# Two conditioned transformer blocks with attention, feed-forward and product-key expert layers

A Trainium2 kernel in Tile, and a series of changes to it. Each change is traced through the code, then its result is given.

The kernel keeps 256 tokens of width 1024 in SBUF and multiplies by most of its weights in float32r, splitting each operand into a high and a low part and accumulating three products in PSUM. Conditioning vectors pass through SiLU and are turned into scale, shift and gain columns by the generators `ada_pe` and `ada`, which the main code resumes a step at a time through `next(first)`, `pump` and `drain`. The key/value prologue resumes `ada_pe` directly; the attention loop then runs 22 staggered iterations in which scores, softmax, transposes, value products and output projections of different heads overlap. Most weights arrive through `_Weights`, which loads and splits a few tiles ahead of their use. Semaphores follow from the tile accesses in program order, so a value is ready for a reader only if its writer was issued earlier by the Python code.

## The inputs

The reference program's inputs, by name, type and shape:

~~~text
x: float32 [1, 256, 1024]
c: float32 [1, 1024]
rel_bias: float32 [32, 16]
att_w_qkv: float32 [1, 1024, 1536]
att_w_o: float32 [1, 1024, 1024]
att_sink: float32 [1, 16]
ret_w_in: float32 [0, 1024, 6144]
ret_w_o: float32 [0, 2048, 1024]
ret_decay_fwd: float32 [0, 4]
ret_decay_bwd: float32 [0, 4]
ada_w: float32 [1, 1024, 6144]
ada_b: float32 [1, 6144]
mix_norm_pre: float32 [1, 1024]
mix_norm_post: float32 [1, 1024]
ffn_norm_pre: float32 [1, 1024]
ffn_norm_post: float32 [1, 1024]
ffn_w_in: float32 [1, 1024, 5632]
ffn_w_out: float32 [1, 2816, 1024]
c_2: float32 [1, 1024]
ctx_2: float32 [1, 256, 1024]
c_ctx_2: float32 [1024]
ada_w_2: float32 [2, 1024, 6144]
ada_b_2: float32 [2, 6144]
ln_g_2: float32 [2, 2, 1024]
ln_b_2: float32 [2, 2, 1024]
ab_w_in_2: float32 [1, 1024, 4096]
ab_w_out_2: float32 [1, 1536, 1024]
diff_lam_2: float32 [1, 4, 64]
diff_norm_g_2: float32 [1, 128]
sgu_ln_g_2: float32 [1, 512]
sgu_ln_b_2: float32 [1, 512]
sgu_w_2: float32 [1, 4, 128, 128]
sgu_b_2: float32 [1, 4, 128]
pool_w_in_2: float32 [1, 1024, 1024]
pool_w_grp_2: float32 [1, 4, 256, 256]
pool_scale_2: float32 [1, 1024]
pool_w_out_2: float32 [1, 1024, 1024]
peer_wq_2: float32 [2, 1024, 2048]
peer_keys_2: float32 [2, 8, 2, 128, 128]
peer_u_2: float32 [2, 16384, 1024]
peer_v_2: float32 [2, 16384, 1024]
~~~

## The kernel

This version passes the check below. Parts that the changes do not touch are left out, as marked.

~~~python
import math
from contextlib import ExitStack
import numpy as np
import concourse.bass as bass
import concourse.tile as tile
from concourse import mybir
from concourse._compat import with_exitstack
F32 = mybir.dt.float32
F32R = mybir.dt.float32r
F16 = mybir.dt.float16
I32 = mybir.dt.int32
U32 = mybir.dt.uint32
AF = mybir.ActivationFunctionType
OP = mybir.AluOpType
AX = mybir.AxisListType.X
P = 128
D = 1024
KD = 8
NTOK = 256
FFT = 22
EPS = 1e-6
LN_EPS = 1e-5
ALPHA = 4.0 ** 0.25
LAM_INIT = 0.8 - 0.6 * math.exp(-0.3 * 0)
NEG = -3.0e38
GSC = 16384.0
PAIRS = [(a, 16 // (a + 1)) for a in range(16)]
NCAND = sum(n for _, n in PAIRS)
C_MPRE, C_MPOST, C_FPRE, C_FPOST = 0, 8, 16, 24
C_AB1, C_AB2 = 32, 80
C_LNG, C_LNB = 176, 208
C_DNG, C_SGUB, C_PSC = 240, 241, 245
C_CC = 253
NCOLS = C_CC + 8
K_ID, K_REV, K_COS, K_SIN, K_CAND = 0, 128, 256, 384, 512
NK = 512 + 64
LOOK = 2
class _Weights:
    def __init__(self, plan, load, split):
        self.plan, self.load, self.split = plan, load, split
        self.raw, self.parts = {}, {}
        self.loaded = self.done = self.used = 0
    def load_to(self, n):
        while self.loaded < min(n, len(self.plan)):
            self.raw[self.loaded] = self.load(self.plan[self.loaded][1])
            self.loaded += 1
    def split_to(self, n):
        while self.done < min(n, len(self.plan)):
# ... lines 49 to 52 left out
            self.load_to(self.done + LOOK)
    def ahead(self, n):
        self.split_to(self.used + n)
    def use(self, key, look=LOOK):
        assert self.plan[self.used][0] == key, (self.plan[self.used][0], key)
        self.split_to(self.used + 1 + look)
        w = self.parts.pop(self.used)
        self.used += 1
        return w
# ... lines 62 to 77 left out
        def u(a, b):
            return [(("u", li, e), t["u"][li, e], None) for e in range(a, b)]
        def v(a, b):
            return [(("v", li, e), t["v"][li, e], BIG[e % 2] if e >= P - TAIL else None) for e in range(a, b)]
        p += u(0, 112) + v(0, 16) + u(112, 128) + v(16, 128)
    return p
TAIL = 4
NEXT = 3
O_TAIL = 2
BIG = ("big", "big")
AB_PUMPS = (1,) * 7 + (0,)
KEEP = 2
ADA_AT = 36
AB_ORDER = (2, 0, 6, 7, 3, 4, 5, 1)
AB_OUT_ORDER = (8, 9, 10, 11, 0, 1, 2, 3, 4, 5, 6, 7)
Q_POOL = (9, 12, 15)
Q_ORDER = ((8,), (9, 0), (10, 1), (11, 2), (12, 3), (13, 4), (14, 5), (15, 6, 7), ())
G_STEP = 1.4
@with_exitstack
def tile_two_blocks(ctx: ExitStack, tc: tile.TileContext, t: dict, taps=None):
# ... lines 98 to 100 left out
    const = ctx.enter_context(tc.tile_pool(name="const", bufs=1))
    p_t4 = ctx.enter_context(tc.tile_pool(name="t4", bufs=4))
    p_raw = ctx.enter_context(tc.tile_pool(name="raw", bufs=5))
    p_hi = ctx.enter_context(tc.tile_pool(name="hi", bufs=3))
    p_lo = ctx.enter_context(tc.tile_pool(name="lo", bufs=3))
    p_h = ctx.enter_context(tc.tile_pool(name="hT", bufs=1))
    p_big = ctx.enter_context(tc.tile_pool(name="big", bufs=7))
    p_s1 = ctx.enter_context(tc.tile_pool(name="s1", bufs=5))
    p_sm = ctx.enter_context(tc.tile_pool(name="sm", bufs=16))
    p_c8 = ctx.enter_context(tc.tile_pool(name="c8", bufs=6))
    p_pk = ctx.enter_context(tc.tile_pool(name="pk", bufs=1))
    ps_mm = ctx.enter_context(tc.tile_pool(name="mm", bufs=8, space=bass.MemoryType.PSUM))
    p_dr = ctx.enter_context(tc.tile_pool(name="dr", bufs=1, space=bass.MemoryType.DRAM))
# ... lines 114 to 116 left out
    def tap(name, src, view=None):
        if name in taps:
            dma(out=taps[name] if view is None else view(taps[name]), in_=src)
    def tap_acc(name, acc):
        if name in taps:
            for i in range(4):
                y = s1(512)
                vec.tensor_copy(out=y, in_=acc[i])
                tap(name, y, lambda a, i=i: a[i // 2 * P:i // 2 * P + P, i % 2 * 512:i % 2 * 512 + 512])
    def mm(shape):
        n = int(np.prod(shape[1:]))
        v = ps_mm.tile([P, 512], F32, tag="mm", name="mm")[:, 0:n]
        return v.rearrange("p (a b) -> p a b", b=shape[2]) if len(shape) == 3 else v
    def t4(n=1024, dt=F32):
        b = p_t4.tile([P, 1024], F32, tag="t4", name="t4")
        return (b if dt == F32 else b.bitcast(dt))[:, 0:n]
    def s1(n=256, dt=F32):
        return p_s1.tile([P, 512], dt, tag="s1", name="s1")[:, 0:n]
    def sm(n):
        return p_sm.tile([P, 16], F32, tag="sm", name="sm")[:, 0:n]
    def c8():
        return p_c8.tile([P, 8], F32, tag="c8", name="c8")
    def big(dt=F32):
        return p_big.tile([P, 4096], dt, tag="big", name="big")
    def big_T(dt, n=16):
        b = big(dt).rearrange("p (k n) -> p k n", n=NTOK)
        return [b[:, i * n:(i + 1) * n, :] for i in range(16 // n)]
    def hT_tiles():
        return (p_h.tile([P, KD, NTOK], F32R, tag="hTh", name="hTh"),
                p_h.tile([P, KD, NTOK], F32R, tag="hTl", name="hTl"))
    def chunks_of(x):
        return [x[:, i // 2, (i % 2) * 512:(i % 2) * 512 + 512] for i in range(4)]
    def load(src):
        r = p_raw.tile([P, 1024], F32, tag="raw", name="raw")
        dma(out=r, in_=src)
        return r
    def hilo(src, hi, lo, eng=None):
        act.activation(out=hi, in_=src, func=AF.Copy)
        (eng or vec).tensor_tensor(out=lo, in0=src, in1=hi.bitcast(F32), op=OP.subtract)
    spare = []
    def split(r, eng):
        if eng and "big" in eng:
            if not spare:
                b = big(F32R).rearrange("p (z c) -> p z c", z=4)
                spare.extend([(b[:, 0], b[:, 1]), (b[:, 2], b[:, 3])])
            hi, lo = spare.pop(0)
        else:
            hi = p_hi.tile([P, 1024], F32R, tag="hi", name="hi")
            lo = p_lo.tile([P, 1024], F32R, tag="lo", name="lo")
        hilo(r, hi, lo, pool if eng and "pool" in eng else vec)
        return hi, lo
    W = _Weights(_plan(t), load, split)
    def mm3(out, parts):
        n = len(parts)
        for i, (sh, sl, mh, ml) in enumerate(parts):
            pe.matmul(out, lhsT=sh, rhs=mh, start=(i == 0), stop=False)
            pe.matmul(out, lhsT=sh, rhs=ml, start=False, stop=False)
            pe.matmul(out, lhsT=sl, rhs=mh, start=False, stop=(i == n - 1))
    def gemm_t(out, w, hT):
        wh, wl = [x.rearrange("p (k c) -> p k c", c=P) for x in w]
        mm3(out, [(wh[:, k, :], wl[:, k, :], hT[0][:, k, :], hT[1][:, k, :]) for k in range(KD)])
    def gemm_n(acc, sT, w, first, last, halves=(0, 1)):
        (sh, sl), (wh, wl) = sT, w
        cs = [slice(c * 512, c * 512 + 512) for c in range(2)]
        for hf in halves:
            o = acc[hf * 2:hf * 2 + 2]
            tk = slice(hf * P, hf * P + P)
            for c in range(2):
                pe.matmul(o[c], lhsT=sh[:, tk], rhs=wh[:, cs[c]], start=first, stop=False)
            for c in range(2):
                pe.matmul(o[c], lhsT=sh[:, tk], rhs=wl[:, cs[c]], start=False, stop=False)
            for c in range(2):
                pe.matmul(o[c], lhsT=sl[:, tk], rhs=wh[:, cs[c]], start=False, stop=last)
    def ramp(left, tail):
        if tail < TAIL:
            return LOOK if left > tail else left
        return min(left + NEXT - 1, LOOK + max(0, tail + 4 - left))
    def gemm_rows(acc, sTs, keys, first=True, pumps=0, tail=2):
        n = len(sTs)
        for k in range(n - tail):
            gemm_n(acc, sTs[k], W.use(keys[k], ramp(n - k, tail)), first and k == 0, False)
            pump(pumps)
        return [(sTs[k], W.use(keys[k], ramp(n - k, tail))) for k in range(n - tail, n)]
    def gemm_tail(acc, tail, hf):
# ... lines 201 to 210 left out
    def fill(budget):
        credit[0] = min(credit[0] + budget, 4.0) if fill_q else 0.0
        while fill_q and credit[0] > 0:
            c, f = fill_q.pop(0)
            f()
            credit[0] -= c
    def fill_all():
        while fill_q:
            fill_q.pop(0)[1]()
    pending = []
    def pump(n):
        while n > 0 and pending:
            try:
                next(pending[0])
                n -= 1
            except StopIteration:
                pending.pop(0)
    def drain():
        pump(10 ** 6)
    mods = [const.tile([P, 48], F32, name=f"mod{i}") for i in range(4)]
    def ada(w, row, mod, bcol, chunks, group=8, loaded=None, also=None):
        chunks = list(chunks)
        nxt = None if loaded else load(w[chunks[0]])
        for i, j in enumerate(chunks):
            if loaded:
                r = loaded[i]
            else:
                r = nxt
                if i + 1 < len(chunks):
                    nxt = load(w[chunks[i + 1]])
            todo = [(r, row, mod)]
            if also:
                todo.insert(0, (also[2], *also[:2]))
            for o, c, m in todo:
                vec.scalar_tensor_tensor(out=o, in0=r, scalar=1.0, in1=c, op0=OP.mult, op1=OP.mult,
                                         accum_out=m[:, j:j + 1])
                if m is not mod:
                    yield
            if j % group == group - 1:
                s = slice(j - group + 1, j + 1)
                for o, c, m in todo:
                    vec.tensor_tensor(out=m[:, s], in0=m[:, s], in1=cols[:, bcol + s.start:bcol + s.stop], op=OP.add)
            yield
    def ada_pe(groups, pieces=None):
        todo = [(g, q) for g in groups for q in range(4)]
        nxt = None if pieces else load(t["ada1n"][todo[0]])
        for i, (g, q) in enumerate(todo):
            if pieces:
                r = pieces[i]
            else:
                r = nxt
                nxt = load(t["ada1n"][todo[i + 1]]) if i + 1 < len(todo) else None
            r = r.rearrange("p (z h n) -> p z h n", z=2, h=2)
            if q == 0:
                b = mm([P, 512])
            for z in range(2):
                c = cols[:, C_CC + 2 * q + z:C_CC + 2 * q + z + 1].to_broadcast([P, 32])
                for h in range(2):
                    o = 64 * z + 32 * h
                    pe.matmul(b[o:o + 32, 0:256], lhsT=c, rhs=r[:, z, h, :], start=q == 0, stop=q == 3)
            if q < 3:
                yield
                continue
            f = s1(256)
            act.activation(out=f, in_=b[:, 0:256], func=AF.Copy)
            yield
            o = b[:, 256:260].rearrange("p (h a) -> p h a", a=2)
            for a in range(2):
                pe.matmul(o[:, :, a], lhsT=f[:, a * P:a * P + P], rhs=strips, start=True, stop=True)
            vec.tensor_tensor(out=mods[0][:, g * 4:g * 4 + 4], in0=b[:, 256:260],
                              in1=cols[:, C_AB1 + g * 4:C_AB1 + g * 4 + 4], op=OP.add)
            yield
    def silu_row(row):
        act.activation(out=row, in_=row, func=AF.Silu)
        return row
    def row_of(col8):
        b = mm([P, P])[0:8, :]
        pe.transpose(b, col8, ident)
        o = s1(P)[0:8, :]
        act.activation(out=o, in_=b, func=AF.Copy)
        d = p_dr.tile([8, P], F32, tag="row", name="row")
        dma(out=d, in_=o)
        return row_dma(d[:, :].rearrange("a b -> (a b)").unsqueeze(0))
    def row_pe(col8):
        out = t4()
        for q in range(2):
            b = mm([P, 4, P])
            for i in range(4):
                pe.matmul(b[:, i, :], lhsT=col8[:, q * 4 + i:q * 4 + i + 1].to_broadcast([P, P]), rhs=ident,
                          start=True, stop=True)
            act.activation(out=out[:, q * 512:q * 512 + 512], in_=b.rearrange("p a b -> p (a b)"), func=AF.Copy)
        return out
    def row_dma(src):
        r = t4()
        dma(out=r, in_=src.partition_broadcast(P))
        return r
    def cmul(a, b):
        o = c8()
        vec.tensor_tensor(out=o, in0=a, in1=b, op=OP.mult)
        return o
# ... lines 311 to 322 left out
    def ln_fold(li, mod):
        o = li * 16
        return fold(mod[:, 32:40], mod[:, 24:32], cols[:, C_LNG + o:C_LNG + o + 8], cols[:, C_LNB + o:C_LNB + o + 8])
    def T_banks(qs=range(4)):
        return {q: mm([P, 2, NTOK]) for q in qs}
    def T_half(bs, src, hf):
        for q, b in bs.items():
            for i in range(2):
                dc = q * 2 + i
                pe.transpose(b[:, i, hf * P:hf * P + P], src[:, hf, dc * P:dc * P + P], ident)
    def T_out(bs, sc, sh, dst, tapname=None, on_vec=(1, 3)):
        for q, b in bs.items():
            f = s1(512).rearrange("p (a b) -> p a b", b=NTOK)
            for i in range(2):
                dc = q * 2 + i
# ... lines 338 to 344 left out
            hilo(f, dst[0][:, q * 2:q * 2 + 2, :], dst[1][:, q * 2:q * 2 + 2, :])
    def T_part(bs, fs, q, hf, sc, sh, dst, e1, e2, e3):
        f, tk = fs[q].rearrange("p (a b) -> p a b", b=NTOK), slice(hf * P, hf * P + P)
        for i in range(2):
            a, o = sc[:, q * 2 + i:q * 2 + i + 1], sh[:, q * 2 + i:q * 2 + i + 1]
            if e1 is act:
                act.activation(out=f[:, i, tk], in_=bs[q][:, i, tk], func=AF.Identity, scale=a, bias=o)
            elif e1:
                e1.tensor_scalar(out=f[:, i, tk], in0=bs[q][:, i, tk], scalar1=a, scalar2=o, op0=OP.mult, op1=OP.add)
        hi, lo = [d[:, 2 * q:2 * q + 2, tk] for d in dst]
        if e2:
            e2.activation(out=hi, in_=f[:, :, tk], func=AF.Copy)
        if e3:
            e3.tensor_tensor(out=lo, in0=f[:, :, tk], in1=hi.bitcast(F32), op=OP.subtract)
    def rsqrt(out, var, eps, mul=1.0):
        n = out.shape[-1]
        v = sm(n)
        vec.tensor_scalar(out=v, in0=var, scalar1=mul, scalar2=eps, op0=OP.mult, op1=OP.add)
        pool.tensor_tensor(out=out, in0=v, in1=mhalf[:, 0:n], op=OP.pow)
    def rms_scale(chunks):
        ss = sm(2)
        for i in range(2):
            act.activation(out=s1(512), in_=chunks[i], func=AF.Square, scale=D ** -0.5, accum_out=ss[:, i:i + 1])
        v = sm(1)
        vec.scalar_tensor_tensor(out=v, in0=ss[:, 0:1], scalar=EPS, in1=ss[:, 1:2], op0=OP.add, op1=OP.add)
        r = sm(1)
        pool.tensor_tensor(out=r, in0=v, in1=mhalf[:, 0:1], op=OP.pow)
        return r
    def rms_mul(src, dst, hf, r):
        c, d = [chunks_of(z)[hf * 2:hf * 2 + 2] for z in (src, dst)]
        act.activation(out=d[0], in_=c[0], func=AF.Copy, scale=r)
        vec.tensor_scalar(out=d[1], in0=c[1], scalar1=r, scalar2=None, op0=OP.mult)
    def rms_half(src, dst, hf):
        rms_mul(src, dst, hf, rms_scale(chunks_of(src)[hf * 2:hf * 2 + 2]))
    def rms_rows(acc, row, hf):
        r = rms_scale(acc[hf * 2:hf * 2 + 2])
        y = [s1(512) for _ in range(2)]
        for i in range(2):
            vec.tensor_tensor(out=y[i], in0=acc[hf * 2 + i], in1=row[:, i * 512:i * 512 + 512], op=OP.mult)
        return y, r
    def rms_residual(yr, X, hf):
        y, r = yr
        for i, x in enumerate(chunks_of(X)[hf * 2:hf * 2 + 2]):
            vec.scalar_tensor_tensor(out=x, in0=y[i], scalar=r, in1=x, op0=OP.mult, op1=OP.add)
    def ln_stats(src):
        n = src.shape[-1]
        k = n // 512
        st_ = p_c8.tile([P, 2, 6], F32, tag="st", name="st")
# ... lines 393 to 399 left out
    def ln_acc(acc, grow, X, i, stats):
        x, c = chunks_of(X)[i], i % 2
        tmp = s1(512)
        vec.tensor_tensor(out=tmp, in0=acc[i], in1=grow[:, c * 512:c * 512 + 512], op=OP.mult)
        vec.scalar_tensor_tensor(out=x, in0=x, scalar=ALPHA, in1=tmp, op0=OP.mult, op1=OP.add)
        vec.bn_stats(out=stats[:, c, :], in_=x)
    def ln_scale(stats):
        mv, r = sm(2), sm(1)
        vec.bn_aggr(out=mv, in_=stats)
        rsqrt(r, mv[:, 1:2], LN_EPS)
        return mv[:, 0:1], r
    def ln_shift(mu, r):
        nb = sm(1)
        vec.scalar_tensor_tensor(out=nb, in0=mu, scalar=-1.0, in1=r, op0=OP.mult, op1=OP.mult)
        return r, nb
    def ln_norm(X, n, i, rn, eng):
        x, o, (r, nb) = chunks_of(X)[i], chunks_of(n)[i], rn
        if eng is act:
            act.activation(out=o, in_=x, func=AF.Identity, scale=r, bias=nb)
        else:
            eng.tensor_scalar(out=o, in0=x, scalar1=r, scalar2=nb, op0=OP.mult, op1=OP.add)
    def new_stats():
        return p_c8.tile([P, 2, 6], F32, tag="st", name="st")
    def T_last(bs, fs, out):
        for q, e in ((0, (act, None, None)), (1, (vec, None, None)), (0, (None, act, vec)), (1, (None, act, None)),
                     (3, (vec, None, None)), (1, (None, None, vec)), (2, (act, act, vec)), (3, (None, act, vec))):
            T_part(bs, fs, q, 1, *out, *e)
    def T_room():
        b = big()
        return [b[:, 512 * q:512 * q + 512] for q in range(4)]
    def ln_last(acc, tail, grow, X, n, lgrow, lbrow, store):
        st_ = [new_stats() for _ in range(2)]
        xc, nn = chunks_of(X), chunks_of(n)
        def aff(i, eng, part):
            row = (lgrow, lbrow)[part][:, i % 2 * 512:i % 2 * 512 + 512]
            eng.tensor_tensor(out=xc[i], in0=(nn, xc)[part][i], in1=row, op=(OP.mult, OP.add)[part])
            if part:
                store(i, xc[i])
        gemm_tail(acc, tail, 0)
# ... lines 439 to 444 left out
        ln_acc(acc, grow, X, 2, st_[1])
        aff(0, pool, 0)
        aff(0, pool, 1)
        aff(1, pool, 0)
        ln_acc(acc, grow, X, 3, st_[1])
        mu, r = ln_scale(st_[1])
        aff(1, pool, 1)
        for i in (2, 3):
            s = slice(i % 2 * 512, i % 2 * 512 + 512)
# ... lines 454 to 458 left out
    def ln_residual(acc, tail, grow, X, n, out, mid=None):
# ... lines 460 to 470 left out
        ln_acc(acc, grow, X, 2, st_[1])
        fs = T_room()
        T_part(bs, fs, 0, 0, *out, act, act, pool)
        ln_acc(acc, grow, X, 3, st_[1])
        q1 = ln_scale(st_[1])
        T_part(bs, fs, 1, 0, *out, act, act, pool)
        T_part(bs, fs, 2, 0, *out, vec, None, None)
        rn = ln_shift(*q1)
        ln_norm(X, n, 3, rn, act)
        ln_norm(X, n, 2, rn, vec)
        T_part(bs, fs, 3, 0, *out, vec, None, None)
        T_part(bs, fs, 2, 0, *out, None, act, pool)
        T_part(bs, fs, 3, 0, *out, None, act, pool)
        if mid:
            mid(0)
        T_half(bs, n, 1)
        T_last(bs, fs, out)
        if mid:
            mid(1)
    def affine(X, n, lgrow, lbrow, engines):
        for i, (xc, nn) in enumerate(zip(chunks_of(X), chunks_of(n))):
            s = slice((i % 2) * 512, (i % 2) * 512 + 512)
            e = engines[i]
            e.tensor_tensor(out=xc, in0=nn, in1=lgrow[:, s], op=OP.mult)
            e.tensor_tensor(out=xc, in0=xc, in1=lbrow[:, s], op=OP.add)
    cols = const.tile([P, NCOLS], F32, name="cols")
    kst = const.tile([P, NK], F32, name="kst")
    xn = big().rearrange("p (z s d) -> p z s d", z=2, s=2)
    X, N = xn[:, 0], xn[:, 1]
    xspill = p_dr.tile([NTOK, D], F32, name="xspill")
    gspill = p_dr.tile([P, NTOK // 8, P, 8], F32, name="gspill")
    crow = t4()
    rb = const.tile([32, 16], F32, name="rb")
    sink = const.tile([P, 16], F32, name="sink")
    oh = t4(512)
    msk = t4(512)
    btab = p_dr.tile([16, 512], F32, name="btab")
    for s in range(2):
        dma(out=X[:, s, :], in_=t["x"][s * P:s * P + P, :])
    dma(out=cols[:, 0:C_AB2], in_=t["cols"][:, 0:C_AB2])
    dma(out=cols[:, C_CC:NCOLS], in_=t["cols"][:, C_CC:NCOLS])
    dma(out=kst[:, 0:256], in_=t["kst"][:, 0:256])
    dma(out=rb, in_=t["rel_bias"])
    dma(out=oh[0:32, :], in_=t["relhot"][0:32, :])
    dma(out=msk[0:16, :], in_=t["relhot"][32:48, :])
    early, kvw = [], big()
    for i, g in enumerate((2, 0, 3, 1)):
        a = big().rearrange("p (c k) -> p c k", c=4)
        for q in range(4):
            dma(out=a[:, q, :], in_=t["ada1n"][g, q])
            early.append(a[:, q, :])
        if i % 2:
            for q in range(i - 1, i + 1):
                dma(out=kvw[:, q * 1024:q * 1024 + 1024], in_=t["att_kv"][q])
    W.load_to(W.used + 2)
    dma(out=sink, in_=t["sink"].partition_broadcast(P))
    dma(out=crow, in_=t["c"].partition_broadcast(P))
    mhalf = const.tile([P, 2], F32, name="mhalf")
    vec.memset(mhalf, -0.5)
    mod1 = mods[0]
    act.activation(out=cols[:, C_CC:NCOLS], in_=cols[:, C_CC:NCOLS], func=AF.Silu)
    ident = kst[:, K_ID:K_ID + P]
    rev = kst[:, K_REV:K_REV + P]
    cosT = kst[:, K_COS:K_COS + P].rearrange("p (s f) -> p s f", s=2)
    sinT = kst[:, K_SIN:K_SIN + P].rearrange("p (s f) -> p s f", s=2)
    cand_c = kst[:, K_CAND:K_CAND + 32]
    strips = const.tile([P, 2], F32, name="strips")
    vec.tensor_tensor(out=strips, in0=ident[:, 0:64:32], in1=ident[:, 64:128:32], op=OP.add)
    first = ada_pe((2, 0, 3, 1), early)
    bs = T_banks()
    b = mm([P, 512])
    pe.matmul(b[0:16, :], lhsT=rb, rhs=oh[0:32, :], start=True, stop=True)
    vec.tensor_tensor(out=msk[0:16, :], in0=b[0:16, :], in1=msk[0:16, :], op=OP.add)
    adma(out=btab, in_=msk[0:16, :])
    for hf in range(2):
        rms_half(X, N, hf)
        T_half(bs, N, hf)
    hT = hT_tiles()
    B2 = big()
    qT = B2[:, 0:2048].rearrange("p (j n) -> p j n", n=NTOK)
    kT = B2[:, 2048:2560].rearrange("p (j n) -> p j n", n=NTOK)
    vR = B2[:, 2560:3072].rearrange("p (s c) -> p s c", c=NTOK)
    kv = B2[:, 3072:4096].rearrange("p (s c) -> p s c", c=512)
    acc = [mm([P, 512]) for _ in range(2)]
    s1c = const.tile([P, 8], F32, name="s1c")
    kvs, fs = {}, {}
    def kv_T(k2):
        fs[k2] = s1(512)
        for hf in range(2):
            T_part(bs, fs, k2, hf, s1c, mod1[:, 0:8], hT, vec if hf else act, act, vec)
    def kv_mm(k2):
        wh, wl = kvs[k2]
        for kk in range(2):
            k = k2 * 2 + kk
            w = slice(kk * 512, kk * 512 + 512)
            for hf in range(2):
                tk = slice(hf * P, hf * P + P)
                pe.matmul(acc[hf], lhsT=hT[0][:, k, tk], rhs=wh[:, w], start=(k == 0), stop=False)
                pe.matmul(acc[hf], lhsT=hT[0][:, k, tk], rhs=wl[:, w], start=False, stop=False)
                pe.matmul(acc[hf], lhsT=hT[1][:, k, tk], rhs=wh[:, w], start=False, stop=(k == 7))
    def ada_steps(n):
        for _ in range(n):
            next(first)
    for part in range(2):
        ada_steps(10 if part == 0 else 7)
        j = part * 4
        vec.scalar_tensor_tensor(out=s1c[:, j:j + 4], in0=mod1[:, 8 + j:12 + j], scalar=1.0,
                                 in1=cols[:, C_MPRE + j:C_MPRE + j + 4], op0=OP.add, op1=OP.mult)
        for k2 in range(part * 2, part * 2 + 2):
            kvs[k2] = split(kvw[:, k2 * 1024:k2 * 1024 + 1024], None)
            kv_T(k2)
        for k2 in range(part * 2, part * 2 + 2):
            if part == 0:
                ada_steps(2 - k2)
            kv_mm(k2)
    silu_row(crow)
    W.ahead(2)
    dma(out=kst[:, 256:], in_=t["kst"][:, 256:])
    dma(out=cols[:, C_AB2:C_CC], in_=t["cols"][:, C_AB2:C_CC])
    biases = [big()[:, 0:8 * 384].rearrange("p (h k) -> p h k", k=384) for _ in range(2)]
    bt = btab[:, :]
    for i in range(2):
        if i:
            W.load_to(W.used + 2)
        dma(out=biases[i], in_=bass.AP(tensor=bt.tensor, offset=bt.offset + 8 * i * 512,
                                       ap=[[1, P], [512, 8], [1, 384]]))
    def q_tile(j):
        b = mm([P, NTOK])
        gemm_t(b, W.use(("q", j), 1), hT)
        act.activation(out=qT[:, j, :], in_=b, func=AF.Copy, scale=0.125)
    for hf in range(2):
        act.activation(out=kv[:, hf, :], in_=acc[hf], func=AF.Copy)
    q_tile(0)
    b = mm([P, 2, NTOK])
    for j in range(2):
        for hf in range(2):
            pe.matmul(b[:, j, (1 - hf) * P:(2 - hf) * P], lhsT=kv[:, hf, j * P:j * P + P], rhs=rev, start=True, stop=True)
    act.activation(out=kT, in_=b, func=AF.Copy)
    b = mm([P, 2, NTOK])
    for hf in range(2):
        pe.matmul(b[:, 1 - hf, :], lhsT=rev, rhs=kv[:, hf, 256:512], start=True, stop=True)
    act.activation(out=vR, in_=b, func=AF.Copy)
    pending.append(ada_pe(range(4, 10)))
    oTh, oTl = big_T(F32R, 8)
    pT_all = big()
    pT_buf = [pT_all[:, 512 * i:512 * i + 512].rearrange("p (s q) -> p s q", q=NTOK) for i in range(8)]
    st = {}
    def a_scores(u):
        j, par = divmod(u, 2)
        kt, g = j // 4, j % 4
        head = (2 * kt + par) * 4 + g
        pr = slice(64 * par, 64 * par + 64)
        sk = sink[:, head:head + 1]
        b = mm([P, 2, NTOK])
        for hf in range(2):
            pe.matmul(b[:, hf, :], lhsT=qT[pr, j, hf * P:hf * P + P], rhs=kT[pr, kt, :], start=True, stop=True)
        lg = s1(512).rearrange("p (s q) -> p s q", q=NTOK)
        for hf in range(2):
            vec.tensor_tensor(out=lg[:, hf, :], in0=b[:, hf, :],
                              in1=biases[head // 8][:, head % 8, P * hf:P * hf + NTOK], op=OP.add)
        m = sm(2)
        vec.tensor_reduce(out=m, in_=lg, axis=AX, op=OP.max)
        nm = sm(2)
        vec.tensor_scalar(out=nm, in0=m, scalar1=sk, scalar2=-1.0, op0=OP.max, op1=OP.mult)
        st["l", u] = lg, nm, sk
    def a_exp(u):
        lg, nm, sk = st.pop(("l", u))
# ... lines 638 to 643 left out
    def a_norm(u):
# ... lines 645 to 648 left out
        vec.tensor_scalar(out=lg[:, 0, :], in0=lg[:, 0, :], scalar1=rc[:, 0:1], scalar2=None, op0=OP.mult)
        act.activation(out=lg[:, 1, :], in_=lg[:, 1, :], func=AF.Copy, scale=rc[:, 1:2])
        st["p", u] = lg
    def a_transpose(u):
        lg = st.pop(("p", u))
        b = mm([P, 2, NTOK])
        for s in range(2):
            for hf in range(2):
                pe.transpose(b[:, s, hf * P:hf * P + P], lg[:, hf, s * P:s * P + P], ident)
        pT = pT_buf[u % 8]
        act.activation(out=pT, in_=b, func=AF.Copy)
        st["t", u] = pT
    def a_values(u):
        j, par = divmod(u, 2)
        pT = st.pop(("t", u))
        if par == 0:
            st["o", j] = mm([P, NTOK])
        o = st["o", j]
        kvh = 2 * (j // 4) + par
        for s in range(2):
            pe.matmul(o[64 * par:64 * par + 64, :], lhsT=vR[:, s, kvh * 64:kvh * 64 + 64], rhs=pT[:, s, :],
                      start=(s == 0), stop=(s == 1))
    def a_out(j):
        hilo(st.pop(("o", j)), oTh[:, j, :], oTl[:, j, :])
    acc_o = []
    def o_tile(k):
        if k == 0:
            acc_o.extend(mm([P, 512]) for _ in range(4))
        gemm_n(acc_o, (oTh[:, k, :], oTl[:, k, :]), W.use(("o", k), 2), k == 0, False)
    for u in range(16 + 6):
        if u == 12:
            prow_c = cmul(mod1[:, 16:24], cols[:, C_MPOST:C_MPOST + 8])
        if 0 <= u - 2 < 16:
            a_norm(u - 2)
        if u < 16:
            a_scores(u)
        if u >= 6 and u % 2 == 0 and (u - 6) // 2 < 8:
            a_out((u - 6) // 2)
        W.ahead(2 if u % 2 else 0)
        pump(1)
        if 0 <= u - 3 < 16:
            a_transpose(u - 3)
        if 0 <= u - 4 < 16:
            a_values(u - 4)
        if u < 16:
            a_exp(u)
        if u % 2 == 0 and u // 2 + 1 < 8:
            q_tile(u // 2 + 1)
        if 16 <= u < 22:
            o_tile(u - 16)
        pump(1)
    acc = acc_o
    prow = row_pe(prow_c)
    tail = gemm_rows(acc, [(oTh[:, k, :], oTl[:, k, :]) for k in range(6, 8)], [("o", k) for k in range(6, 8)], False, tail=O_TAIL)
    gemm_tail(acc, tail, 0)
    y0 = rms_rows(acc, prow, 0)
    drain()
    s2c, b2c = fold(mod1[:, 32:40], mod1[:, 24:32], cols[:, C_FPRE:C_FPRE + 8])
    rms_residual(y0, X, 0)
    gemm_tail(acc, tail, 1)
    y1 = rms_rows(acc, prow, 1)
    rx = rms_scale(chunks_of(X)[0:2])
    rms_residual(y1, X, 1)
    bs = T_banks()
    hT = hT_tiles()
    rms_mul(X, N, 0, rx)
    T_half(bs, N, 0)
    rx = rms_scale(chunks_of(X)[2:4])
    out, fs = (s2c, b2c, hT), T_room()
    T_part(bs, fs, 0, 0, *out, act, act, pool)
    T_part(bs, fs, 2, 0, *out, vec, None, None)
    rms_mul(X, N, 1, rx)
    T_part(bs, fs, 1, 0, *out, act, act, pool)
    T_part(bs, fs, 3, 0, *out, vec, None, None)
    T_part(bs, fs, 2, 0, *out, None, act, pool)
    T_part(bs, fs, 3, 0, *out, None, act, pool)
    T_half(bs, N, 1)
    T_last(bs, fs, out)
    W.ahead(2)
    cT = big_T(F32R, 8)
    CB = big()
# ... lines 730 to 734 left out
    for hf in range(2):
        dma(out=N[:, hf, :], in_=t["ctx"][hf * P:hf * P + P, :])
    mod2, mod3, modc = mods[1], mods[2], mods[3]
    pending.append(ada(t["ada2"][0], crow2, mod2, C_AB2, range(0, 16), also=(ccrow, modc, CB[:, 0:1024])))
    pending.append(ada(t["ada1"], crow, mod1, C_AB1, range(40, 48)))
    pending.append(ada(t["ada2"][0], crow2, mod2, C_AB2, range(16, 40)))
    uh, ul = big_T(F32R)[0], big_T(F32R)[0]
    uh2, ul2 = big_T(F32R, 8)
    uT = [(uh[:, j, :], ul[:, j, :]) if j < 16 else (uh2[:, j - 16, :], ul2[:, j - 16, :]) for j in range(FFT)]
    def ff_post(j, b):
        a = s1()
        act.activation(out=a, in_=b[:, 0, :], func=AF.Silu)
        u = s1()
        vec.tensor_tensor(out=u, in0=a, in1=b[:, 1, :], op=OP.mult)
        hilo(u, uT[j][0], uT[j][1])
    prev = None
    for j in range(FFT):
        b = mm([P, 2, NTOK])
        gemm_t(b[:, 0, :], W.use(("fi", j, 0)), hT)
        if j == 0:
            silu_row(ccrow)
            silu_row(crow2)
        if prev is not None:
            ff_post(*prev)
        pump(2 if j < 16 else 1)
        gemm_t(b[:, 1, :], W.use(("fi", j, 1)), hT)
        prev = (j, b)
# ... lines 762 to 770 left out
    for k in range(FFT - 4):
        if k == FFT - 6:
            prow = row_of(cmul(mod1[:, 40:48], cols[:, C_FPOST:C_FPOST + 8]))
        gemm_n(acc, uT[k], W.use(("fo", k)), k == 0, False)
        pump(k % 2)
    tail = gemm_rows(acc, uT[-4:], [("fo", k) for k in range(FFT - 4, FFT)], False, 0)
    sc, sh = fold(mod2[:, 8:16], mod2[:, 0:8])
    QB = big()
# ... lines 779 to 783 left out
    lam = const.tile([P, 4], F32, name="lam")
    def rope(o, hf):
# ... lines 786 to 790 left out
        r3 = r.rearrange("p (g z f) -> p g z f", z=2, f=32)
        tb = s1(512).rearrange("p (z g f) -> p z g f", z=2, f=32)
        vec.tensor_tensor(out=tb[:, 0], in0=bb, in1=sn, op=OP.mult)
        vec.tensor_tensor(out=tb[:, 1], in0=a, in1=sn, op=OP.mult)
        vec.tensor_tensor(out=r3[:, :, 0, :], in0=a, in1=cs, op=OP.mult)
        vec.tensor_tensor(out=r3[:, :, 1, :], in0=bb, in1=cs, op=OP.mult)
        pool.tensor_tensor(out=r3[:, :, 0, :], in0=r3[:, :, 0, :], in1=tb[:, 0], op=OP.subtract)
        pool.tensor_tensor(out=r3[:, :, 1, :], in0=r3[:, :, 1, :], in1=tb[:, 1], op=OP.add)
        return r
    def nat_T(r, dst):
        b = mm([P, 4, P])
        for i in range(4):
            pe.transpose(b[:, i, :], r[:, i * P:i * P + P], ident)
        act.activation(out=dst, in_=b, func=AF.Copy)
    todo = []
    def do_next():
        if todo:
            todo.pop(0)()
    def ab_evac(gidx, o4):
        q4 = gidx % 2 * 4
        q5 = gidx % 2 * 512
        if gidx < 4:
            dst, off = (qT, 0) if gidx < 2 else (kT, 256)
            rs = {}
            def rot(hf):
                rs[hf] = rope(o4[hf], hf)
            def ctx_copy(hf):
                rs[2 + hf] = t4(512)
                act.activation(out=rs[2 + hf], in_=o4[2 + hf], func=AF.Copy)
            steps = [lambda: rot(0), lambda: rot(1), lambda: nat_T(rs[0], dst[:, q4:q4 + 4, off:off + P]),
                     lambda: nat_T(rs[1], dst[:, q4:q4 + 4, off + P:off + 2 * P])]
# ... lines 822 to 831 left out
    def ab_group(gidx, pumps=0, lead=0):
# ... lines 833 to 836 left out
        csrc = [(cT, i - 2, o4[i]) for i in o4]
        def tile_mm(k2, w, srcs):
            wh, wl = w
            for (s, hf, o) in srcs:
# ... lines 841 to 875 left out
    iota2 = const.tile([P, P, 2], F16, name="iota2")
    cand16 = const.tile([P, 2, 8, 16], F16, name="cand16")
    rank16 = const.tile([P, 16, 16], F16, name="rank16")
    dng = const.tile([P, 1], F32, name="dng")
# ... lines 880 to 974 left out
    def d_mix(u):
        e, rc = st.pop(("m", u))
        vec.scalar_tensor_tensor(out=e[0], in0=e[0], scalar=rc[:, 0:1], in1=e[1], op0=OP.mult, op1=OP.add)
        st["p", u] = e[0]
# ... lines 979 to 994 left out
    def d_squares(h):
        ob = st["o", h]
        ss = sm(2)
        for z in range(2):
            act.activation(out=s1(P), in_=ob[:, z, :], func=AF.Square, accum_out=ss[:, z:z + 1])
        st["q", h] = ss
    def d_rms(h):
        r = sm(2)
        rsqrt(r, st.pop(("q", h)), LN_EPS, 1.0 / P)
        st["r", h] = r
# ... lines 1005 to 1011 left out
    def d_flip(h):
        on = st.pop(("n", h))
        b = st["o", h].rearrange("p a b -> p (a b)")[:, 256:512]
        for z in range(2):
            pe.transpose(b[:, z * P:z * P + P], on[:, z * P:z * P + P], ident)
    def d_out(h):
        b = st.pop(("o", h)).rearrange("p a b -> p (a b)")[:, 256:512]
        f = s1()
        act.activation(out=f, in_=b, func=AF.Copy, scale=dng)
        hilo(f, cat[h][0], cat[h][1])
    def at(u, first, step=2, n=8):
        h, odd = divmod(u - first, step)
        return h if not odd and 0 <= h < n else None
# ... lines 1025 to 1068 left out
    def peer(li, hT, zacc, mod, before_a, ada_next, after):
        A = {}
# ... lines 1071 to 1082 left out
        pk16 = p_pk.tile([P, 2, NTOK // 2, 2, 2], F16, tag="pk16", name="pk16")
        def grp(g):
            return A[g].rearrange("p (i n) -> p i n", n=NTOK)
        def q_group(g):
            b = mm([P, NTOK])
            gemm_t(b, W.use(("wq", li, g)), hT)
            return b
        nat = big()[:, 0:2048].rearrange("p (s d) -> p s d", s=2)
        def q_flip(g):
            b = mm([P, NTOK])
            for hf in range(2):
                pe.transpose(b[:, hf * P:hf * P + P], nat[:, hf, g * P:g * P + P], ident)
            return b
        def q_evac(g, b):
            act.activation(out=qh[:, g, :], in_=b, func=AF.Copy)
# ... lines 1098 to 1130 left out
        def bs_bp():
            b = tops["b"]
            return (b[:, 0:256].rearrange("p (h k) -> p h k", k=16),
                    b[:, 256:512].bitcast(U32).rearrange("p (h k) -> p h k", k=16))
        def best(h):
            bs, bp = bs_bp()
            top16([(cs[:, i, :], bs[:, i, :], bp[:, i, :]) for i in (h, h + 1)])
        def ranks(part):
            ends = scr16[:, 0:4096].rearrange("p (z j h k) -> p z j h k", z=2, j=8, k=16)
            if part == 0:
# ... lines 1141 to 1158 left out
        def pick(z, h):
# ... lines 1160 to 1165 left out
            vec.tensor_tensor(out=e5, in0=e5, in1=dup[:, z, h:h + 4].unsqueeze(3).to_broadcast([P, 4, 16, 8, 2]), op=OP.mult)
        def pick_sum(z, part):
            e = scr16[:, z * 4096:z * 4096 + 4096].rearrange("p (h n) -> p h n", n=256)
            for n in ((128,), (64, 32), (16,))[part]:
                out = e[:, :, 0:n] if n > 16 else i12[:, z * 256:z * 256 + 256].rearrange("p (h k) -> p h k", k=16)
                vec.tensor_tensor(out=out, in0=e[:, :, 0:n], in1=e[:, :, n:2 * n], op=OP.add)
        def gates():
            bs, bp = bs_bp()
            vec.tensor_tensor(out=gt, in0=bs, in1=bs[:, :, 0:1].to_broadcast([P, 16, 16]), op=OP.subtract)
            act.activation(out=gt, in_=gt, func=AF.Exp)
        def shares():
            dn = sm(16)
            vec.tensor_reduce(out=dn, in_=gt, axis=AX, op=OP.add)
            vec.reciprocal(out=dn, in_=dn)
            vec.scalar_tensor_tensor(out=gt, in0=gt, scalar=GSC, in1=dn.unsqueeze(2).to_broadcast([P, 16, 16]),
                                     op0=OP.mult, op1=OP.mult)
# ... lines 1182 to 1242 left out
        def g_read(k):
            g, h = divmod(k, 4)
            held["gr", k] = t4().rearrange("p (b i n) -> p b i n", b=8, n=8)
            dma(out=held["gr", k], in_=gspill[:, h * 8:h * 8 + 8, g * 16:g * 16 + 16, :])
        def g_times(k):
            g, h = divmod(k, 4)
            ag = grp(g)[:, :, h * 64:h * 64 + 64].rearrange("p i (b n) -> p b i n", n=8)
            vec.tensor_tensor(out=ag, in0=held.pop(("gr", k)), in1=ag, op=OP.mult)
        def queue_g0():
            for i in range(8):
                fill_q.append((0.7, lambda i=i: [1 < i < 6 and g_read(i - 2), i > 3 and g_times(i - 4)]))
# ... lines 1254 to 1273 left out
        def a_flush():
            while a_post:
                a_post.pop(0)()
        def w_pair(e2, room=None):
# ... lines 1278 to 1283 left out
            held["w", e2] = wh, wl
        def v_tile(e, nxt=True):
            if ("w", e // 2) not in held:
                w_pair(e // 2)
# ... lines 1288 to 1367 left out
        def rows(hf):
            if hf == 0:
                held.extend(W.use(key(k), 1 - k) for k in range(2))
                zacc.extend(mm([P, 512]) for _ in range(4))
            for k in range(2):
                gemm_n(zacc, (hT()[0][:, k, :], hT()[1][:, k, :]), held[k], k == 0, False, (hf,))
# ... lines 1374 to 1381 left out
        def before_a():
            affine(X, n, *rows, [pool] * 4)
            dma(out=xspill.rearrange("(s p) d -> p s d", p=P), in_=X)
# ... lines 1385 to 1391 left out
    def crow_next():
        row = row_dma(t["c_2"])
        silu_row(row)
        yield from ada(t["ada2"][0], row, mod2, C_AB2, range(40, 48))
        yield from ada(t["ada2"][1], row, mod3, C_AB2 + 48, range(0, 48))
    hT = {}
    zacc, pool_in = early_rows(lambda k: ("pi", k), lambda: hT)
    def to_pool():
        o, o2 = C_LNG + 8, C_LNB + 8
        sc, sh = fold(mod3[:, 8:16], mod3[:, 0:8], cols[:, o:o + 8], cols[:, o2:o2 + 8])
        hT.update(enumerate(hT_tiles()))
        return (sc, sh, hT.values()), pool_in
    xn, rows = layer_tail(0, acc, tail, grow, scsh, mod2, xn, to_pool, crow_next)
    X, N = xn[:, 0], xn[:, 1]
    W.ahead(2)
    PB = big()
# ... lines 1408 to 1459 left out
    def store(i, x):
        dma(out=t["out"][i // 2 * P:i // 2 * P + P, i % 2 * 512:i % 2 * 512 + 512], in_=x)
    layer_tail(1, acc, tail, grow, scsh, mod3, xn, lambda: store)
def _t5_bucket(rel):
    n = np.abs(rel)
    nf = np.maximum(n, 1).astype(np.float32)
    large = 8 + (np.log(nf / np.float32(8)) / np.float32(math.log(128 / 8)) * np.float32(8)).astype(np.int32)
    large = np.minimum(large, 15)
    return np.where(rel > 0, 16, 0) + np.where(n < 8, n, large)
def _shape_constants():
# ... lines 1470 to 1474 left out
    col = np.tile(np.arange(64, dtype=f), 4)
# ... lines 1476 to 1496 left out
    iota = np.tile(np.repeat(np.arange(P), 4).astype(f), (P, 1))
    return {"iota": iota, "kst": kst, "relhot": relhot, "band": band}
def _layout(i):
    def tT(w, n):
        return w.reshape(KD, P, n, P).transpose(2, 1, 0, 3).reshape(n, P, 1024)
    def colv(v):
        return v.reshape(-1, P).T
# ... lines 1504 to 1538 left out
def kernel(**inputs):
# ... lines 1540 to 1544 left out
    for name, a in arrays.items():
        t[name] = nc.dram_tensor(f"in_{name}_dram", a.shape, mybir.dt.from_np(a.dtype), kind="ExternalInput").ap()
    t["out"] = nc.dram_tensor("out_0_dram", (NTOK, D), F32, kind="ExternalOutput").ap()
# ... lines 1548 to 1552 left out
~~~

## The check

Each version is built for the chip and then run in the instruction-level simulator with its race detector on. The run must end, and the outputs must be finite and agree with the reference within bounds. A version can fail by a data race (a PSUM bank conflict among them), a semaphore race, a deadlock, NaN or inf, wrong values, a read of memory that it has not written, or a refusal by the build. The simulator fills memory that was never written with NaN and refuses most reads of bytes that still belong to an earlier tile. Tile gives a tile its slot at its first write; tiles of one tag take their slots in the order in which the code first writes them, while other ready work may be reordered; a deadlock over slots is found when the kernel is built.

## Change 1, to the kernel above

~~~diff
--- before.py
+++ after.py
@@ -254,6 +254,17 @@
     def ada_pe(groups, pieces=None):
         todo = [(g, q) for g in groups for q in range(4)]
         nxt = None if pieces else load(t["ada1n"][todo[0]])
+        done = []
+        def finish(g, b):
+            f = s1(256)
+            act.activation(out=f, in_=b[:, 0:256], func=AF.Copy)
+            def columns():
+                o = b[:, 256:260].rearrange("p (h a) -> p h a", a=2)
+                for a in range(2):
+                    pe.matmul(o[:, :, a], lhsT=f[:, a * P:a * P + P], rhs=strips, start=True, stop=True)
+                vec.tensor_tensor(out=mods[0][:, g * 4:g * 4 + 4], in0=b[:, 256:260],
+                                  in1=cols[:, C_AB1 + g * 4:C_AB1 + g * 4 + 4], op=OP.add)
+            done.append(columns)
         for i, (g, q) in enumerate(todo):
             if pieces:
                 r = pieces[i]
@@ -268,18 +279,14 @@
                 for h in range(2):
                     o = 64 * z + 32 * h
                     pe.matmul(b[o:o + 32, 0:256], lhsT=c, rhs=r[:, z, h, :], start=q == 0, stop=q == 3)
-            if q < 3:
-                yield
-                continue
-            f = s1(256)
-            act.activation(out=f, in_=b[:, 0:256], func=AF.Copy)
+            while done:
+                done.pop()()
+            if q == 3:
+                finish(g, b)
             yield
-            o = b[:, 256:260].rearrange("p (h a) -> p h a", a=2)
-            for a in range(2):
-                pe.matmul(o[:, :, a], lhsT=f[:, a * P:a * P + P], rhs=strips, start=True, stop=True)
-            vec.tensor_tensor(out=mods[0][:, g * 4:g * 4 + 4], in0=b[:, 256:260],
-                              in1=cols[:, C_AB1 + g * 4:C_AB1 + g * 4 + 4], op=OP.add)
-            yield
+        yield
+        while done:
+            done.pop()()
     def silu_row(row):
         act.activation(out=row, in_=row, func=AF.Silu)
         return row
@@ -568,20 +575,21 @@
                 pe.matmul(acc[hf], lhsT=hT[0][:, k, tk], rhs=wh[:, w], start=(k == 0), stop=False)
                 pe.matmul(acc[hf], lhsT=hT[0][:, k, tk], rhs=wl[:, w], start=False, stop=False)
                 pe.matmul(acc[hf], lhsT=hT[1][:, k, tk], rhs=wh[:, w], start=False, stop=(k == 7))
-    def ada_steps(n):
-        for _ in range(n):
-            next(first)
+    for i in range(4):
+        next(first)
     for part in range(2):
-        ada_steps(10 if part == 0 else 7)
+        for i in range(5):
+            next(first, None)
         j = part * 4
         vec.scalar_tensor_tensor(out=s1c[:, j:j + 4], in0=mod1[:, 8 + j:12 + j], scalar=1.0,
                                  in1=cols[:, C_MPRE + j:C_MPRE + j + 4], op0=OP.add, op1=OP.mult)
         for k2 in range(part * 2, part * 2 + 2):
             kvs[k2] = split(kvw[:, k2 * 1024:k2 * 1024 + 1024], None)
             kv_T(k2)
+        if part == 0:
+            for i in range(3):
+                next(first)
         for k2 in range(part * 2, part * 2 + 2):
-            if part == 0:
-                ada_steps(2 - k2)
             kv_mm(k2)
     silu_row(crow)
     W.ahead(2)
@@ -685,7 +693,6 @@
         if u >= 6 and u % 2 == 0 and (u - 6) // 2 < 8:
             a_out((u - 6) // 2)
         W.ahead(2 if u % 2 else 0)
-        pump(1)
         if 0 <= u - 3 < 16:
             a_transpose(u - 3)
         if 0 <= u - 4 < 16:
@@ -696,7 +703,7 @@
             q_tile(u // 2 + 1)
         if 16 <= u < 22:
             o_tile(u - 16)
-        pump(1)
+        pump(1 + u % 2)
     acc = acc_o
     prow = row_pe(prow_c)
     tail = gemm_rows(acc, [(oTh[:, k, :], oTl[:, k, :]) for k in range(6, 8)], [("o", k) for k in range(6, 8)], False, tail=O_TAIL)
~~~

The change defers each group's column matmuls in `ada_pe` to the next item's step, recounts the `next(first)` calls around `kv_T` and `kv_mm`, and pumps once per attention iteration, twice on odd ones. Two things are to be checked: whether `mod1[:, 4:8]` is written before `kv_T(2)` and `kv_T(3)` read it, and whether five `s1` slots suffice while `f` is held across `a_scores`.

`ada_pe` now yields once per item, so 16 items give yields 1 to 16, and the bare `yield` behind the loop is the 17th. A group's `columns` runs in the step after its fourth item. For groups (2, 0, 3, 1) that is step 5 for columns 8 to 11, step 9 for 0 to 3, step 13 for 12 to 15, and step 18 for group 1, behind the bare `yield`.

The prologue resumes `first` 4 + 5 + 3 + 5 = 17 times. Part 1's `s1c` finds `mod1[:, 12:16]` written. `kv_T(2)`, however, passes `sh[:, 4:5]` as `bias` to its first activation, and `kv_T(3)` needs columns 6 and 7. The 18th resume has not come, so `mod1[:, 4:8]` has no writer before these reads.

In the attention loop `lg` of `a_scores(u)` lives until `a_transpose` three iterations later, so four are live at once. `f` makes five, which `p_s1` has, and each iteration pumps at least once. The break is therefore at `kv_T(2)`, which reads shift columns never written.

Verdict: it reads memory that it has not written, or goes out of bounds.

Result: the version read memory that it had not written, or went out of bounds.

~~~text
RuntimeError: Attempt to read data for sbuf tensor mod0_95 (id: 6) accessed memory that's uninitialized
~~~

## Change 2, to the kernel above

~~~diff
--- before.py
+++ after.py
@@ -254,6 +254,17 @@
     def ada_pe(groups, pieces=None):
         todo = [(g, q) for g in groups for q in range(4)]
         nxt = None if pieces else load(t["ada1n"][todo[0]])
+        done = []
+        def finish(g, b):
+            f = s1(256)
+            act.activation(out=f, in_=b[:, 0:256], func=AF.Copy)
+            def columns():
+                o = b[:, 256:260].rearrange("p (h a) -> p h a", a=2)
+                for a in range(2):
+                    pe.matmul(o[:, :, a], lhsT=f[:, a * P:a * P + P], rhs=strips, start=True, stop=True)
+                vec.tensor_tensor(out=mods[0][:, g * 4:g * 4 + 4], in0=b[:, 256:260],
+                                  in1=cols[:, C_AB1 + g * 4:C_AB1 + g * 4 + 4], op=OP.add)
+            done.append(columns)
         for i, (g, q) in enumerate(todo):
             if pieces:
                 r = pieces[i]
@@ -268,18 +279,14 @@
                 for h in range(2):
                     o = 64 * z + 32 * h
                     pe.matmul(b[o:o + 32, 0:256], lhsT=c, rhs=r[:, z, h, :], start=q == 0, stop=q == 3)
-            if q < 3:
-                yield
-                continue
-            f = s1(256)
-            act.activation(out=f, in_=b[:, 0:256], func=AF.Copy)
+            while done:
+                done.pop()()
+            if q == 3:
+                finish(g, b)
             yield
-            o = b[:, 256:260].rearrange("p (h a) -> p h a", a=2)
-            for a in range(2):
-                pe.matmul(o[:, :, a], lhsT=f[:, a * P:a * P + P], rhs=strips, start=True, stop=True)
-            vec.tensor_tensor(out=mods[0][:, g * 4:g * 4 + 4], in0=b[:, 256:260],
-                              in1=cols[:, C_AB1 + g * 4:C_AB1 + g * 4 + 4], op=OP.add)
-            yield
+        yield
+        while done:
+            done.pop()()
     def silu_row(row):
         act.activation(out=row, in_=row, func=AF.Silu)
         return row
@@ -568,20 +575,21 @@
                 pe.matmul(acc[hf], lhsT=hT[0][:, k, tk], rhs=wh[:, w], start=(k == 0), stop=False)
                 pe.matmul(acc[hf], lhsT=hT[0][:, k, tk], rhs=wl[:, w], start=False, stop=False)
                 pe.matmul(acc[hf], lhsT=hT[1][:, k, tk], rhs=wh[:, w], start=False, stop=(k == 7))
-    def ada_steps(n):
-        for _ in range(n):
-            next(first)
+    for i in range(4):
+        next(first)
     for part in range(2):
-        ada_steps(10 if part == 0 else 7)
+        for i in range(5):
+            next(first, None)
         j = part * 4
         vec.scalar_tensor_tensor(out=s1c[:, j:j + 4], in0=mod1[:, 8 + j:12 + j], scalar=1.0,
                                  in1=cols[:, C_MPRE + j:C_MPRE + j + 4], op0=OP.add, op1=OP.mult)
         for k2 in range(part * 2, part * 2 + 2):
             kvs[k2] = split(kvw[:, k2 * 1024:k2 * 1024 + 1024], None)
             kv_T(k2)
+        if part == 0:
+            for i in range(3):
+                next(first)
         for k2 in range(part * 2, part * 2 + 2):
-            if part == 0:
-                ada_steps(2 - k2)
             kv_mm(k2)
     silu_row(crow)
     W.ahead(2)
@@ -610,7 +618,7 @@
     for hf in range(2):
         pe.matmul(b[:, 1 - hf, :], lhsT=rev, rhs=kv[:, hf, 256:512], start=True, stop=True)
     act.activation(out=vR, in_=b, func=AF.Copy)
-    pending.append(ada_pe(range(4, 10)))
+    pending.append(ada(t["ada1"], crow, mod1, C_AB1, range(16, 36)))
     oTh, oTl = big_T(F32R, 8)
     pT_all = big()
     pT_buf = [pT_all[:, 512 * i:512 * i + 512].rearrange("p (s q) -> p s q", q=NTOK) for i in range(8)]
@@ -685,7 +693,6 @@
         if u >= 6 and u % 2 == 0 and (u - 6) // 2 < 8:
             a_out((u - 6) // 2)
         W.ahead(2 if u % 2 else 0)
-        pump(1)
         if 0 <= u - 3 < 16:
             a_transpose(u - 3)
         if 0 <= u - 4 < 16:
@@ -696,7 +703,7 @@
             q_tile(u // 2 + 1)
         if 16 <= u < 22:
             o_tile(u - 16)
-        pump(1)
+        pump(1 + u % 2)
     acc = acc_o
     prow = row_pe(prow_c)
     tail = gemm_rows(acc, [(oTh[:, k, :], oTl[:, k, :]) for k in range(6, 8)], [("o", k) for k in range(6, 8)], False, tail=O_TAIL)
~~~

The change defers the column work in `ada_pe`, recounts the `next(first)` calls, lowers the attention loop's pumping, and replaces the queued `ada_pe(range(4, 10))` by `ada` over chunks 16 to 35. Two things are to be checked: whether `mod1[:, 32:40]` is fully written with its bias before `fold` forms `s2c` and `b2c`, and whether `mod1[:, 4:8]` is written before `kv_T(2)` reads it.

`ada` writes one column per chunk through `accum_out=m[:, j:j + 1]` and adds the bias to eight columns when `j % group == group - 1`. Over `range(16, 36)` that holds at j = 23 and j = 31. Columns 32 to 35 get sums without bias, and 36 to 39 get no write. The loop pumps 22 + 11 = 33 times against 20 yields, so `drain()` has nothing to add. `fold(mod1[:, 32:40], ...)` receives four unbiased and four unwritten columns.

The prologue resumes `first` 4 + 5 + 3 + 5 = 17 times. Each of the 16 items takes one step, and a group's `columns` runs in the following step. For the last group, 1, step 17 only leaves the loop and stops at the bare `yield`; `columns` stands behind it. `kv_T(2)` then passes `sh[:, 4:5]` as an activation's `bias` while `mod1[:, 4:8]` has no writer.

That fault is met first: `kv_T(2)` stands before the attention loop and fills the `hT` that `q_tile(0)` reads, while `fold` stands after the loop.

Verdict: it reads memory that it has not written, or goes out of bounds.

Result: the version read memory that it had not written, or went out of bounds.

~~~text
RuntimeError: Attempt to read data for sbuf tensor mod0_95 (id: 6) accessed memory that's uninitialized
~~~

## Change 3, to the kernel above

~~~diff
--- before.py
+++ after.py
@@ -685,7 +685,6 @@
         if u >= 6 and u % 2 == 0 and (u - 6) // 2 < 8:
             a_out((u - 6) // 2)
         W.ahead(2 if u % 2 else 0)
-        pump(1)
         if 0 <= u - 3 < 16:
             a_transpose(u - 3)
         if 0 <= u - 4 < 16:
@@ -696,7 +695,7 @@
             q_tile(u // 2 + 1)
         if 16 <= u < 22:
             o_tile(u - 16)
-        pump(1)
+        pump((u > 1) + (u > 16))
     acc = acc_o
     prow = row_pe(prow_c)
     tail = gemm_rows(acc, [(oTh[:, k, :], oTl[:, k, :]) for k in range(6, 8)], [("o", k) for k in range(6, 8)], False, tail=O_TAIL)
~~~

The change removes the attention loop's middle `pump(1)` and makes the last one `pump((u > 1) + (u > 16))`, leaving any remaining `ada_pe` steps to `drain()`. Two things are to be checked: whether `mod1[:, 16:24]` is fully written before `cmul` reads it at `u == 12`, and whether five `s1` slots suffice when `f` is held from one pump across the next `a_scores`.

Each group of `ada_pe(range(4, 10))` takes five steps: three for q = 0 to 2, one ending after `f` is copied, one ending after the columns are added into `mods[0]`. The new pump takes no step at u = 0 and 1, one for each u from 2 to 16, and two from 17 to 21. Step 5, in u = 6, writes columns 16 to 19; step 10, in u = 11, writes 20 to 23. The `cmul` heading u = 12 follows both. After u = 21, 25 of 30 steps are done, and `drain()` issues the other five before `fold(mod1[:, 32:40], ...)`.

`lg` of `a_scores(u)` is kept until `a_transpose(u)` in iteration u + 3, so `a_scores(u)` has four live. `f` is taken at steps 4, 9 and 14, ending u = 5, 10 and 15, and its matmuls come one iteration later, across at most one `a_scores`. Four and one make the five of `p_s1`. Step 19 falls in u = 18, after the last `a_scores`, and in `drain()` `f` joins the two `y` tiles of `rms_rows`. Of the eight `mm` slots, from u = 16 `acc_o` holds four, and a value product, a transpose and the generator hold at most one each.

Verdict: it passes the check.

Result: the version passed the check.

## Change 4, to the kernel above

~~~diff
--- before.py
+++ after.py
@@ -554,10 +554,21 @@
     acc = [mm([P, 512]) for _ in range(2)]
     s1c = const.tile([P, 8], F32, name="s1c")
     kvs, fs = {}, {}
-    def kv_T(k2):
-        fs[k2] = s1(512)
+    def kv_prep(k2):
+        j = k2 * 2
+        kvs[k2] = split(kvw[:, k2 * 1024:k2 * 1024 + 1024], "pool")
+        for i in range(4):
+            if i == 2 and k2:
+                kv_T(k2 - 1, None, vec)
+                kv_mm(k2 - 1)
+            next(first)
+        vec.scalar_tensor_tensor(out=s1c[:, j:j + 2], in0=mod1[:, 8 + j:10 + j], scalar=1.0,
+                                 in1=cols[:, C_MPRE + j:C_MPRE + j + 2], op0=OP.add, op1=OP.mult)
+    def kv_T(k2, eng, lo):
+        if eng:
+            fs[k2] = s1(512)
         for hf in range(2):
-            T_part(bs, fs, k2, hf, s1c, mod1[:, 0:8], hT, vec if hf else act, act, vec)
+            T_part(bs, fs, k2, hf, s1c, mod1[:, 0:8], hT, eng, eng, lo)
     def kv_mm(k2):
         wh, wl = kvs[k2]
         for kk in range(2):
@@ -568,25 +579,18 @@
                 pe.matmul(acc[hf], lhsT=hT[0][:, k, tk], rhs=wh[:, w], start=(k == 0), stop=False)
                 pe.matmul(acc[hf], lhsT=hT[0][:, k, tk], rhs=wl[:, w], start=False, stop=False)
                 pe.matmul(acc[hf], lhsT=hT[1][:, k, tk], rhs=wh[:, w], start=False, stop=(k == 7))
-    def ada_steps(n):
-        for _ in range(n):
-            next(first)
-    for part in range(2):
-        ada_steps(10 if part == 0 else 7)
-        j = part * 4
-        vec.scalar_tensor_tensor(out=s1c[:, j:j + 4], in0=mod1[:, 8 + j:12 + j], scalar=1.0,
-                                 in1=cols[:, C_MPRE + j:C_MPRE + j + 4], op0=OP.add, op1=OP.mult)
-        for k2 in range(part * 2, part * 2 + 2):
-            kvs[k2] = split(kvw[:, k2 * 1024:k2 * 1024 + 1024], None)
-            kv_T(k2)
-        for k2 in range(part * 2, part * 2 + 2):
-            if part == 0:
-                ada_steps(2 - k2)
-            kv_mm(k2)
-    silu_row(crow)
+    for k2 in range(4):
+        kv_prep(k2)
+        if k2 == 1:
+            vec.tensor_tensor(out=msk[0:16, :], in0=b[0:16, :], in1=msk[0:16, :], op=OP.add)
+            adma(out=btab, in_=msk[0:16, :])
+        kv_T(k2, act, None)
+    W.ahead(0)
+    kv_T(3, None, vec)
     W.ahead(2)
+    kv_mm(3)
     dma(out=kst[:, 256:], in_=t["kst"][:, 256:])
-    dma(out=cols[:, C_AB2:C_CC], in_=t["cols"][:, C_AB2:C_CC])
+    dma(out=cols[:, C_AB2:], in_=t["cols"][:, C_AB2:])
     biases = [big()[:, 0:8 * 384].rearrange("p (h k) -> p h k", k=384) for _ in range(2)]
     bt = btab[:, :]
     for i in range(2):
~~~

The change recasts the key/value prologue as four `kv_prep` rounds of four `next(first)` calls, adds a `msk`/`btab` update, drops `silu_row(crow)` and widens the late `cols` load. Two things are to be checked: whether `mod1` columns are written before each `s1c` computation and `kv_T` reads them, and whether `crow` and `cols[:, C_CC:NCOLS]` hold SiLU values at every later read.

The generator is unchanged: each group of (2, 0, 3, 1) takes five steps and writes its columns in the fifth. So `mod1[:, 8:12]` is written in step 5 and `mod1[:, 0:4]` in step 10. `kv_prep(0)` calls `next(first)` four times, and step 4 ends at the yield behind `act.activation(out=f, ...)`, ahead of the column matmuls. The next statement computes `s1c[:, 0:2]` from `in0=mod1[:, 8:10]`. Step 5 belongs to `kv_prep(1)`, so this read is issued one step before its writer and finds memory that holds no result. `kv_T(0, act, None)` likewise takes `mod1[:, 0:2]` six steps early.

`cols[:, C_CC:NCOLS]` received SiLU in place. `dma(out=cols[:, C_AB2:], in_=t["cols"][:, C_AB2:])` covers columns 80 to 260 and puts raw values back over 253 to 260, which `ada_pe(range(4, 10))` multiplies. With `silu_row(crow)` deleted, `crow` keeps its loaded values as well. Adding `b` to `msk` again also doubles the bias in `btab`. These faults spoil values used after the prologue; the `s1c` read in round 0 is met first.

Verdict: it reads memory that it has not written, or goes out of bounds.

Result: the version read memory that it had not written, or went out of bounds.

~~~text
RuntimeError: Attempt to read data for sbuf tensor mod0_95 (id: 6) accessed memory that's uninitialized
~~~

## Change 5, to the kernel above

~~~diff
--- before.py
+++ after.py
@@ -579,9 +579,10 @@
         for k2 in range(part * 2, part * 2 + 2):
             kvs[k2] = split(kvw[:, k2 * 1024:k2 * 1024 + 1024], None)
             kv_T(k2)
+        if part == 0:
+            for i in range(3):
+                next(first)
         for k2 in range(part * 2, part * 2 + 2):
-            if part == 0:
-                ada_steps(2 - k2)
             kv_mm(k2)
     silu_row(crow)
     W.ahead(2)
~~~

The change issues three steps of `first` together before both part-0 `kv_mm` calls, where two steps preceded `kv_mm(0)` and one preceded `kv_mm(1)`. Two things are to be checked: whether the steps taken in all write `mod1[:, 4:8]` and `mod1[:, 12:16]` before part 1 reads them, and whether eight `mm` slots suffice for `bs`, `acc` and the `ada_pe` bank in the new order.

`ada_steps(10)` finishes groups 2 and 0, at five steps each, and writes `mod1[:, 8:12]` and `mod1[:, 0:4]`. The three `next(first)` calls are steps 11 to 13, items q = 0 to 2 of group 3. `ada_steps(7)` in part 1 takes steps 14 to 20: group 3 writes columns 12 to 15 in step 15, and group 1 writes 4 to 7 in step 20. Both precede part 1's `s1c` and `kv_T(2)`. The total is 10 + 3 + 7 = 20, exactly the generator's yields, so no call meets `StopIteration`.

Step 11 first writes group 3's bank, and `kv_mm(0)` then first writes `acc[0]` and `acc[1]`. With the four banks of `bs` that is seven of the eight `mm` slots, and `kv_T(0)` and `kv_T(1)` have already read two of the four. Group 1's bank at step 16 follows the column addition of step 15 that ends group 3's. Each `mm` tile fills a 2 KiB bank, and the Trainium skill's "PSUM — Partial Sum Buffer" page confines a starting matmul's clearing to its own bank, so `acc` keeps its sums.

Verdict: it passes the check.

Result: the version passed the check.

## Change 6, to the kernel above

~~~diff
--- before.py
+++ after.py
@@ -545,6 +545,10 @@
     for hf in range(2):
         rms_half(X, N, hf)
         T_half(bs, N, hf)
+        if hf == 0:
+            silu_row(crow)
+    b = mm([P, 512])
+    pe.matmul(b[0:16, :], lhsT=rb, rhs=oh[0:32, :], start=True, stop=True)
     hT = hT_tiles()
     B2 = big()
     qT = B2[:, 0:2048].rearrange("p (j n) -> p j n", n=NTOK)
~~~

The change adds a `silu_row(crow)` after the first half of the `rms_half` loop and, after that loop, a matmul of `rb` and `oh` into a newly requested `b`. Two things are to be checked: whether the added `b` obtains and gives back an `mm` slot without blocking `bs`, `acc` or `ada_pe`, and whether `crow` holds SiLU applied exactly once when `ada` reads it.

The earlier `b` is read by `vec.tensor_tensor(out=msk[0:16, :], ...)` before the loop, and that read ends its use. The new `b` has a single access, the matmul of `rb` and `oh`, so its slot comes back when that matmul ends and waits on no later tile. Counted together, four banks of `bs`, two of `acc`, one of `ada_pe` and this one make eight, the `bufs` of `ps_mm`. The extra product is unused but blocks nothing.

`silu_row` works in place: `act.activation(out=row, in_=row, func=AF.Silu)`. The added call applies it to `crow` after the first half of the loop. The line `silu_row(crow)` behind the `kv_mm` loop still stands and applies it again to the result. A loaded value 1.0 becomes 0.731 and then 0.493. The reader `ada(t["ada1"], crow, mod1, C_AB1, range(40, 48))` is queued after both, so `mod1[:, 40:48]` holds sums over SiLU of SiLU. `row_of(cmul(mod1[:, 40:48], ...))` builds the feed-forward gain `prow` from those columns, and the output is finite but wrong.

Verdict: it gives wrong values.

Result: the version gave wrong values.

~~~text
output 0 (1, 256, 1024): relative error 2.648e-01 (under 2e-2 is asked for); farthest at (0, 226, 919): 0.5966410636901855 for -2.2534759044647217
~~~
